# Two-layer token mixer: attention, short convolution and gated linear attention

A Trainium2 kernel in raw Bass, and a series of changes to it. Each change is traced through the code, then its result is given.

Each engine runs its own instruction stream, and counted semaphores order the streams; some of them start at `SEED`. Per layer, DVE splits weight tiles, PE projects them into `psP`, and ACT stores the results to `proj_dram` while modulation sums pass through `psT` into `mod_raw`. After a `fence`, attention runs per key head and query head, and a further `fence` opens the loop over `PAIRS` of gated linear attention heads. Inside that loop PE interleaves eight fills, half products of the output projection left in `psT` or `psO`, which DVE scales by a column of `mod` and adds to `old`. Pool runs the convolution on tiles that SP loads into `cin`, and the second half of the output projection follows the last fence of the layer.

## The inputs

The reference program's inputs, by name, type and shape:

~~~text
x_prompt: float32 [1, 128, 2048]
x_sample: float32 [1, 512, 2048]
cache_k: float32 [1, 2, 128, 2, 128]
cache_v: float32 [1, 2, 128, 2, 128]
state_gla: float32 [1, 2, 2, 4, 64, 128]
c: float32 [1, 2048]
c_ctx: float32 [2048]
w_mod: float32 [2, 2048, 6144]
b_mod: float32 [2, 6144]
norm_w: float32 [2, 2048]
w_in: float32 [2, 2048, 6176]
q_norm_w: float32 [2, 128]
k_norm_w: float32 [2, 128]
conv_w: float32 [2, 3, 512]
gla_a_up: float32 [2, 2, 16, 256]
gla_a_bias: float32 [2, 2, 256]
gla_norm_w: float32 [2, 128]
w_out: float32 [2, 2048, 2048]
final_norm_w: float32 [2048]
~~~

## The kernel

This version passes the check below. Parts that the changes do not touch are left out, as marked.

~~~python
from contextlib import ExitStack
import numpy as np
import concourse.bass as bass
from concourse import mybir
F32 = mybir.dt.float32
F32R = mybir.dt.float32r
ALU = mybir.AluOpType
ACT = mybir.ActivationFunctionType
AX = mybir.AxisListType
P = 128
SEQ, DEC, PAST = 128, 512, 128
TOK = DEC + SEQ
TT = TOK // P
DEPTH = 2
D = 2048
KT = D // P
HD = 128
HEADS, KVH = 8, 2
GROUP = HEADS // KVH
KEYS = DEC + PAST
CH = 64
NCH = TOK // CH
DEC_CH = DEC // CH
GLA_H, DK, DV, RANK = 4, 64, 128, 16
PAIRS = GLA_H // 2
TAU = 16.0
GRID_W = 64
EPS = 1e-6
ATT_W, KV_W, CONV_W, GKW, GVW = HEADS * HD, KVH * HD, D // 4, GLA_H * DK, GLA_H * DV
CONV_T = CONV_W // P
SIZES = [ATT_W, KV_W, KV_W, ATT_W, CONV_W, CONV_W, CONV_W, CONV_W, GKW, GKW, GVW, GVW]
T_AQ, T_AK, T_AV, T_AG, T_CH, T_CB, T_CC, T_CG, T_GQ, T_GK, T_GV, T_GG, T_LR = [
    int(x) // P for x in np.cumsum([0] + SIZES)]
RUNS = [(T_AQ, (T_AG - T_AQ) // 2, False), (T_GQ, (T_GG - T_GQ) // 2, False), (T_AG, (T_CH - T_AG) // 2, True),
        (T_GG, (T_LR - T_GG) // 2, True)]
RUN_PAIRS = sum(n for _, n, _ in RUNS)
IN_PAIRS = RUN_PAIRS + HEADS
FENCES = 4
OUT_PAIRS = KT // 2
HALF_K = KT // 2
assert HEADS == HALF_K
MOD_T = 3 * KT
MOD_N = 512
MOD_CHUNKS = 2 * D // MOD_N
GATE_STEP, NEXT_STEP = KT // RUN_PAIRS, 2 * KT // RUN_PAIRS
MOD_STEP = GATE_STEP + NEXT_STEP
def mod_step(l):
    return MOD_STEP if l + 1 < DEPTH else GATE_STEP
FILL = KT // PAIRS
LR_W = 2 * RANK
R_BMOD, R_NORM, R_Q, R_K = 0, MOD_T, MOD_T + KT, MOD_T + KT + 1
R_CONV = R_K + 1
R_ABIAS = R_CONV + 3 * CONV_T
R_GNORM = R_ABIAS + 2 * PAIRS
ROWS = R_GNORM + 1
HALF = TOK // 2
AT = 512 - HALF
CLAMP = 40.0 * TAU
STATES = DEC_CH + 1 + SEQ // CH + 1
def state_at(z, chunk):
    if chunk < DEC_CH:
        return chunk if z == 0 else DEC_CH - 1 - chunk
    n = chunk - DEC_CH
    return DEC_CH + 1 + (n if z == 0 else SEQ // CH - 1 - n)
STEPS = [(n, DEC_CH - 1 - n) for n in range(DEC_CH - 1)] + [(DEC_CH + n, NCH - 1 - n) for n in range(SEQ // CH)]
NAMES = """gla_lr_in x_part0 x_part1 rows_in x_in consts_in rows_turned vecs_ready head_ready embed_turned x_taken x_squared
# ... lines 67 to 77 left out
SEED = 1
SEEDED = """x_acc x_part0 x_part1 conv_out wmod_used0 wmod_used1 wmod_used2 wmod_used3 split0 split1 mod_half mod_acc
# ... lines 80 to 82 left out
def backbone(nc, io):
    with ExitStack() as ctx:
        def sb(name, shape, dtype=F32, stack=ctx):
            return stack.enter_context(nc.sbuf_tensor(name, shape, dtype))
        s = {name: ctx.enter_context(nc.semaphore(name)) for name in NAMES}
        proj_dram = nc.dram_tensor("proj_scratch", [T_LR + 1, P, TOK], F32)
        x_dram = nc.dram_tensor("x_scratch", [P, KT, TOK], F32)
# ... lines 90 to 110 left out
            def ps_(name, shape, dtype=F32, stack=proj_space):
                return sb(name, shape, dtype, stack)
# ... lines 113 to 115 left out
                def mx(name, shape, dtype=F32, stack=mixers):
                    return sb(name, shape, dtype, stack)
# ... lines 118 to 161 left out
        psP = [ctx.enter_context(nc.psum_tensor(f"psP{i}", [P, 1024], F32)) for i in range(2)]
        psT = ctx.enter_context(nc.psum_tensor("psT", [P, 1024], F32))
        psO = ctx.enter_context(nc.psum_tensor("psO", [P, 1024], F32))
        FIRST, SECOND = IN_PAIRS, IN_PAIRS + OUT_PAIRS
        per_layer = IN_PAIRS + 2 * OUT_PAIRS
        block = ctx.enter_context(nc.Block())
        def fill_place(f):
            return psT if f in (1, 3, 7) else psO
        def fence(eng, n):
            eng.drain().then_inc(s["phase_over"], 1)
            eng.wait_ge(s["phase_over"], 4 * n)
        @block.sync
        def _(sp):
# ... lines 175 to 192 left out
            def weight_pair(w, first, i, occ):
                for slot in range(2):
                    sp.wait_ge(s[f"split{slot}"], occ + i + SEED)
                    sp.dma_start(raw[slot][:], w[:, :, bass.ds((i * 2 + slot) * P + first * P, P)])\
                        .then_inc(s[f"raw_in{slot}"], 16)
# ... lines 198 to 215 left out
            for l in range(DEPTH):
# ... lines 217 to 256 left out
                def half_weights(half, j, i, base):
                    sp.wait_ge(s[f"split{j % 2}"], occ + base + i + SEED)
                    sp.dma_start(raw[j % 2][:, 0:HALF_K, :], w_out[:, half * HALF_K:(half + 1) * HALF_K,
                                                                   bass.ds(i * (2 * P) + j % 2 * P, P)])\
                        .then_inc(s[f"raw_in{j % 2}"], 16)
                def old_x(j, i):
                    sp.dma_start(old[j % 2][:], x_dram[:, bass.ds(i * 2 + j % 2, 1), :].rearrange("p a t -> p (a t)"))\
                        .then_inc(s[f"old_in{j % 2}"], 16)
                def conv_in(j):
                    sp.wait_ge(s["conv_out"], 2 * (j + l * CONV_T) + SEED)
                    for m, first in enumerate((T_CH, T_CB, T_CC)):
                        sp.dma_start(cin[:, m, :], proj_dram[j + first]).then_inc(s["conv_in"], 16)
                def fill_in(j):
                    if j >= 2:
                        half_weights(0, j, j // 2, FIRST)
                    sp.wait_ge(s[f"x_part{j % 2}"], 16 * (l * OUT_PAIRS + j // 2) + SEED)
                    old_x(j, j // 2)
# ... lines 274 to 277 left out
                for pr in range(PAIRS):
# ... lines 279 to 297 left out
                    fill_in(FILL * pr + 2)
                    sp.dma_start(gg[:], proj_dram[pr * 2 + T_GG:pr * 2 + T_GG + 2].rearrange("a p t -> p a t"))\
                        .then_inc(s["gla_in"], 16)
                    fill_in(FILL * pr + 3)
                    sp.dma_start(cgate[:, 2 * pr:2 * pr + 2], proj_dram[T_CG + 2 * pr:T_CG + 2 * pr + 2]
                                 .rearrange("a p t -> p a t")).then_inc(s["cg_in"], 16)
                    conv_in(2 * pr)
                    for f in range(4, FILL):
                        fill_in(FILL * pr + f)
                        if f == FILL // 2:
                            conv_in(2 * pr + 1)
                    if pr + 1 < PAIRS:
                        fill_in(FILL * (pr + 1))
                        fill_in(FILL * (pr + 1) + 1)
                for j in range(2):
                    half_weights(1, j, 0, SECOND)
                for j in range(2):
                    sp.wait_ge(s[f"x_part{j}"], 16 * (l + 1) * OUT_PAIRS + SEED)
                for j in range(2):
# ... lines 317 to 328 left out
        def _(pe):
            def spread(out, lhsT, rhs, start=True, stop=True):
                pe.matmul(out[:, 0:512], lhsT, rhs[:, 0:512], start=start, stop=stop)
                return pe.matmul(out[:, 512:TOK], lhsT, rhs[:, 512:TOK], start=start, stop=stop)
            pe.wait_ge(s["ones_set"], 1)
            pe.wait_ge(s["consts_in"], 16 * 2)
            pe.wait_ge(s["rows_in"], 16 * 10)
            pe.transpose(psO[:, 0:3 * KT], head_rows[:], ident[0:3 * KT, 0:3 * KT]).then_inc(s["rows_turned"], 1)
            pe.transpose(psT[:, 0:ROWS], rows[0:ROWS, :], ident[0:ROWS, 0:ROWS]).then_inc(s["rows_turned"], 1)
            pe.wait_ge(s["x_in"], 16 * TT)
            for k in range(KT):
# ... lines 340 to 344 left out
            for l in range(1, DEPTH):
                pe.wait_ge(s["rows_in"], 16 * (10 + 7 * l))
                pe.wait_ge(s["vecs_ready"], l)
                pe.transpose(psT[:, 0:ROWS], rows[0:ROWS, :], ident[0:ROWS, 0:ROWS]).then_inc(s["rows_turned"], 1)
            pe.wait_ge(s["head_ready"], 1)
            pe.wait_ge(s["vecs_ready"], DEPTH)
            with pe.Fori(0, MOD_CHUNKS // 2) as i:
                for half in range(2):
                    if half == 0:
                        pe.wait_ge(s["mod_taken"], i + SEED)
                    for q in range(4):
                        pe.wait_ge(s[f"wmod_in{q}"], i * 32 + (half * 16 + 16))
# ... lines 357 to 381 left out
            def pair(i, occ, operand=None, done=0):
                for slot in range(2):
                    pe.wait_ge(s[f"split{slot}"], i + occ + 1 + SEED)
                    pe.wait_ge(s[f"taken{slot}"], i + occ + SEED)
                    project(slot, operand if slot == 0 else None, done).then_inc(s[f"tile_done{slot}"], 1)
# ... lines 387 to 413 left out
            def mod_sums(l, u):
                pe.wait_ge(s["mod_acc"], u + l * RUN_PAIRS + 1 + SEED)
                pe.wait_ge(s["mod_taken"], u + l * RUN_PAIRS + MOD_CHUNKS // 2 + SEED)
                for n in range(mod_step(l)):
                    for v in range(2):
                        mm = pe.matmul(psT[:, 2 * n + v:2 * n + v + 1], macc[:, v, n * P:(n + 1) * P],
                                       ones[:, 0:1], start=True, stop=True)
                mm.then_inc(s["mod_summed"], 1)
            for l in range(DEPTH):
# ... lines 423 to 437 left out
                with pe.Fori(0, KVH) as g:
# ... lines 439 to 441 left out
                    pe.wait_ge(s["gated"], hd0 + SEED)
                    spread(psO, ones[:], ksq).then_inc(s["k_stat"], 1)
                    pe.wait_ge(s["k_normed"], kv + 1 + SEED)
                    pe.matmul(psO[:, 0:DEC], rotate[:], kn[:, 0:DEC], start=True, stop=True).then_inc(s["k_rot"], 1)
                    pe.wait_ge(s["v_in"], kv * 16 + 16)
                    pe.wait_ge(s["ck_in"], kv * 16 + 16)
# ... lines 448 to 466 left out
                        def turn(i):
                            pe.wait_ge(s["probs_scaled"], hd * TT + i + 1)
                            pe.wait_ge(s["pt_copied"], hd * TT + i + SEED)
                            for j in range(KEYS // P if i < TT - 1 else 1):
                                mm = pe.transpose(psT[:, j * P:(j + 1) * P], probs[i % 2][:, j * P:(j + 1) * P], ident[:])
                            mm.then_inc(s["prob_turned"], 1)
# ... lines 473 to 497 left out
                                      start=(j == 0), stop=(j == TT - 1))
                        pe.matmul(psO[:, DEC:TOK], vals[:, TT - 1, :], probs_p[:], start=True, stop=True)\
                            .then_inc(s["pv_done"], 1)
                fence(pe, FENCES * l + 3)
                with pe.Fori(0, PAIRS) as pr:
                    gp = pr + l * PAIRS
                    def fill(*tiles):
                        for f in tiles:
                            n = pr * (FILL // 2) + (f // 2 + occ + FIRST)
                            if f == 3:
                                pe.wait_ge(s["g_tok"], gp * 4 + 2 + SEED)
                            if f == 7:
                                pe.wait_ge(s["g_ovar"], gp * 2 + 2 + SEED)
                            done = {5: ("taken0", n + 1 + SEED), 6: ("taken1", n + SEED)}
                            half_tile(f, fill_place(f), n, done.get(f, (f"taken{f % 2}", n + SEED)),
                                      l * KT if f == 0 else None)
                    fill(0, 1)
                    pe.wait_ge(s["gla_lr_in"], gp * 16 * 3 + 16 * 3)
                    pe.wait_ge(s["g_out"], gp * 2 + SEED)
                    for z in range(2):
                        spread(psP[z], aup[:, z, :], lr).then_inc(s["g_logit"], 1)
                    pe.wait_ge(s["taken1"], pr * (FILL // 2) + (occ + FIRST + 1 + SEED))
                    pe.wait_ge(s["gla_in"], gp * 16 * 6 + 16 * 6)
                    for hh in range(2):
                        pe.wait_ge(s["g_tok"], gp * 4 + hh + SEED)
                        for i in range(TT):
                            mm = pe.transpose(psT[:, i * P:(i + 1) * P], gv[:, hh, i * P:(i + 1) * P], ident[:])
# ... lines 525 to 531 left out
                            pe.wait_ge(s["g_z"], gp * 2 + 2)
                        for z in range(2):
                            for hh in range(2):
                                part = slice(hh * DK, (hh + 1) * DK)
                                mm = pe.matmul(psP[i % 2][:, hh * 512 + z * P:][:, 0:P],
                                               kt_[part, z, i * P:(i + 1) * P], qt[part, z, i * P:(i + 1) * P],
                                               start=True, stop=True)
                        mm.then_inc(s["g_att"], 1)
                    pe.wait_ge(s["g_hat"], gp * 4 + 4)
                    pe.wait_ge(s["taken1"], pr * (FILL // 2) + (occ + FIRST + 2 + SEED))
                    for z in range(2):
                        pe.wait_ge(s["g_tok"], gp * 4 + 2 + z + SEED)
                        for i in range(TT):
                            mm = pe.transpose(psT[:, i * P:(i + 1) * P], gm[:, z, i * P:(i + 1) * P], ident[:])
                        mm.then_inc(s["g_turned"], 1)
                    pe.wait_ge(s["g_tok"], gp * 4 + 4 + SEED)
                    pe.wait_ge(s["g_masked"], gp * TT + TT)
                    for n, (fwd, bwd) in enumerate(STEPS):
                        if n >= 2:
# ... lines 551 to 572 left out
                    for hh in range(2):
                        pe.wait_ge(s["g_osq"], gp * 2 + hh + 1)
                        pe.wait_ge(s["g_ovar"], gp * 2 + hh + SEED)
                        spread(psT, ones[:], stage[hh]).then_inc(s["g_ostat"], 1)
                    fill(6, 7)
                fence(pe, FENCES * l + 4)
# ... lines 579 to 585 left out
            fence(pe, FENCES * DEPTH + 1)
            spread(psO, ones[:], sq_sum).then_inc(s["stat_summed"], 1)
            for k in range(KT):
                pe.wait_ge(s["y_scaled"], k + 1)
# ... lines 590 to 595 left out
        def _(act):
            act.wait_ge(s["rows_turned"], 1)
            act.activation(head[:], psO[:, 0:3 * KT], ACT.Copy).then_inc(s["head_ready"], 1)
            act.wait_ge(s["head_ready"], 1)
            act.activation(cond[:].rearrange("p k v -> p v k"), head[:, 0:2 * KT].rearrange("p (v k) -> p v k", v=2),
                           ACT.Silu).then_inc(s["head_ready"], 1)
            act.wait_ge(s["rows_turned"], 2)
            act.activation(vecs[:, 0, :], psT[:, 0:ROWS], ACT.Copy).then_inc(s["vecs_ready"], 1)
            for k in range(KT):
                act.wait_ge(s["embed_turned"], k + 1)
                act.activation(xf[:, k, :], psP[k % 2][:, 0:TOK], ACT.Copy).then_inc(s["x_taken"], 1)
            for l in range(1, DEPTH):
                act.wait_ge(s["rows_turned"], l + 2)
                act.activation(vecs[:, l, :], psT[:, 0:ROWS], ACT.Copy).then_inc(s["vecs_ready"], 1)
            with act.Fori(0, MOD_CHUNKS // 2) as i:
                for half in range(2):
# ... lines 612 to 615 left out
                act.activation(mod_raw[:, 0, bass.ds(i * (2 * MOD_N // P), 2 * MOD_N // P), :].rearrange("p a b -> p (a b)"),
                               psO[:, 0:4 * MOD_N // P], ACT.Copy).then_inc(s["mod_taken"], 1)
            def ln_exp(src, tmp, out, ready, n, ln_sem, exp_sem):
                act.wait_ge(s[ready], n + (SEED if ready in SEEDED else 0))
                act.activation(tmp, src, ACT.Ln).then_inc(s[ln_sem], 1)
                act.wait_ge(s[ln_sem], n)
                act.activation(out, tmp, ACT.Exp, scale=-0.5).then_inc(s[exp_sem], 1)
            for l in range(DEPTH):
                occ = l * per_layer
                fence(act, FENCES * l + 1)
                ln_exp(r_a[:], rstd[:], r_b[:], "stat_var", l + 1, "stat_ln", "stat_exp")
                act.wait_ge(s["mod_ready"], 2 * l + 1)
                with act.Fori(0, KT // 2) as i:
                    for slot in range(2):
                        act.wait_ge(s[f"scaled{slot}"], i + l * KT // 2 + 1)
                        for v, part in ((0, slice(0, DEC)), (1, slice(DEC, TOK))):
                            a = act.activation(stage[slot][:, part], xt[slot][:, part], ACT.Identity,
                                               bias=mod[:, bass.ds(i * 2 + slot, 1), v:v + 1].rearrange("p a b -> p (a b)"),
                                               scale=mod_a[:, bass.ds(i * 2 + slot, 1), v:v + 1].rearrange("p a b -> p (a b)"))
                            a.then_inc(s[f"shifted{slot}"], 1)
                        act.wait_ge(s[f"shifted{slot}"], i * 2 + l * KT + 2)
# ... lines 637 to 640 left out
                for run, (first, pairs, gate) in enumerate(RUNS):
                    with act.Fori(0, pairs) as i:
                        for slot in range(2):
                            act.wait_ge(s[f"stored{slot}"], i * 16 + (before + l * IN_PAIRS) * 16 + SEED)
                            act.wait_ge(s[f"tile_done{slot}"], i + occ + before + 1 + SEED)
                            act.activation(stage[slot][:], psP[slot][:, AT:AT + TOK], ACT.Silu if gate else ACT.Copy)\
                                .then_inc(s[f"taken{slot}"], 1)
                            act.wait_ge(s[f"taken{slot}"], i + occ + before + 1 + SEED)
                            act.dma_start(proj_dram[bass.ds(i * 2 + (slot + first), 1)].rearrange("a p t -> p (a t)"),
                                          stage[slot][:]).then_inc(s[f"stored{slot}"], 16)
                        act.wait_ge(s["mod_summed"], i + before + l * RUN_PAIRS + 1 + SEED)
                        m = act.activation(mod_raw[:, l, bass.ds((i + before) * GATE_STEP + 2 * KT, GATE_STEP), :]
                                           .rearrange("p a b -> p (a b)"), psT[:, 0:2 * GATE_STEP], ACT.Copy)
                        if l + 1 < DEPTH:
                            m = act.activation(mod_raw[:, l + 1, bass.ds((i + before) * NEXT_STEP, NEXT_STEP), :]
                                               .rearrange("p a b -> p (a b)"), psT[:, 2 * GATE_STEP:2 * MOD_STEP], ACT.Copy)
                        m.then_inc(s["mod_taken"], 1)
                    before += pairs
                for slot in range(2):
                    act.wait_ge(s[f"stored{slot}"], 16 * (IN_PAIRS * l + RUN_PAIRS) + SEED)
                act.wait_ge(s["lr_done"], l + 1)
                act.activation(stage[0][0:LR_W, :], psP[0][0:LR_W, AT:AT + TOK], ACT.Copy).then_inc(s["lr_taken"], 1)
                act.wait_ge(s["lr_taken"], l + 1)
                act.dma_start(proj_dram[T_LR, 0:LR_W, :], stage[0][0:LR_W, :]).then_inc(s["lr_stored"], 16)
                act.wait_ge(s["lr_stored"], 16 * (l + 1))
                fence(act, FENCES * l + 2)
                with act.Fori(0, KVH) as g:
# ... lines 668 to 674 left out
                    act.wait_ge(s["kv_stored"], kv * 32 + SEED)
                    act.activation(newk[:], psT[:, 0:P], ACT.Copy).then_inc(s["kv_ready"], 1)
                    act.activation(keys[:, DEC:KEYS], psT[:, P:2 * P], ACT.Copy).then_inc(s["kv_ready"], 1)
                    act.activation(vals[:, 0:TT, :], psT[:, 2 * P:2 * P + TOK].rearrange("p (a b) -> p a b", b=P), ACT.Copy)\
                        .then_inc(s["kv_ready"], 1)
# ... lines 680 to 686 left out
                    with act.Fori(0, GROUP) as h:
# ... lines 688 to 693 left out
                        def prob(i):
                            width = KEYS if i < TT - 1 else SEQ
                            act.wait_ge(s["nm_ready"], hd * TT + i + 1)
                            act.wait_ge(s["prob_turned"], hd * TT + max(i - 1, 0) + SEED)
                            act.activation(probs[i % 2][:, 0:width], psP[1][:, 0:width], ACT.Exp,
                                           bias=nm[:, i:i + 1], scale=qs[:, i:i + 1], accum_out=sums[:, i:i + 1])\
                                .then_inc(s["probs_made"], 1)
                        def take(i):
                            act.wait_ge(s["prob_turned"], hd * TT + i + 1 + SEED)
                            if i < TT - 1:
                                act.activation(probs_t[:, :, i * P:(i + 1) * P],
                                               psT[:, 0:KEYS].rearrange("p (a b) -> p a b", b=P), ACT.Copy)\
                                    .then_inc(s["pt_copied"], 1)
                            else:
                                act.activation(probs_p[:], psT[:, 0:P], ACT.Copy).then_inc(s["pt_copied"], 1)
                        def take_tile(slot):
                            n = g * GROUP + h
                            act.wait_ge(s[f"stored{slot}"], n * 16 + (RUN_PAIRS + l * IN_PAIRS) * 16 + SEED)
                            act.wait_ge(s[f"tile_done{slot}"], n + occ + RUN_PAIRS + 1 + SEED)
                            act.activation(stage[slot][:], psP[0][:, AT:AT + TOK], ACT.Copy).then_inc(s[f"taken{slot}"], 1)
                            act.wait_ge(s[f"taken{slot}"], n + occ + RUN_PAIRS + 1 + SEED)
                            act.dma_start(proj_dram[bass.ds(n * 2 + (slot + T_CH), 1)].rearrange("a p t -> p (a t)"),
                                          stage[slot][:]).then_inc(s[f"stored{slot}"], 16)
# ... lines 717 to 735 left out
                    def keep_sum(f):
                        act.wait_ge(s[f"taken{f % 2}"], pr * (FILL // 2) + (f // 2 + occ + FIRST + 1 + SEED))
                        act.dma_start(x_dram[:, bass.ds(pr * FILL + f, 1), :].rearrange("p a t -> p (a t)"), old[f % 2][:])\
                            .then_inc(s[f"x_part{f % 2}"], 16)
# ... lines 740 to 799 left out
        def _(dve):
# ... lines 801 to 810 left out
            def refine(out, v, r0, tmp, exp_sem, n, step_sem, base, scale=None):
                dve.wait_ge(s[exp_sem], n)
                dve.scalar_tensor_tensor(tmp, r0, -0.5, r0, ALU.mult, ALU.mult).then_inc(s[step_sem], 1)
                dve.wait_ge(s[step_sem], base + 1)
                dve.tensor_tensor(tmp, tmp, v, ALU.mult).then_inc(s[step_sem], 1)
                dve.wait_ge(s[step_sem], base + 2)
                return dve.scalar_tensor_tensor(out, tmp, 1.5, r0, ALU.add, ALU.mult)
            def split(slot, i, occ, whole):
                dve.wait_ge(s[f"raw_in{slot}"], (i + occ) * 16 + 16)
                dve.wait_ge(s[f"tile_done{slot}"], i + occ + SEED)
                dve.tensor_copy(high[slot][:], raw[slot][:]).then_inc(s[f"high{slot}"], 1)
                dve.wait_ge(s[f"high{slot}"], i + whole + 1)
                dve.tensor_tensor(low[slot][:], raw[slot][:], high[slot][:].bitcast(F32), ALU.subtract)\
                    .then_inc(s[f"split{slot}"], 1)
# ... lines 825 to 834 left out
            def split_half(j, n, whole):
                slot, part = j % 2, slice(j // 2 % 2 * HALF_K, (j // 2 % 2 + 1) * HALF_K)
                dve.wait_ge(s[f"raw_in{slot}"], n * 16 + 16)
                dve.wait_ge(s[f"tile_done{slot}"], n - 1 + SEED)
                dve.tensor_copy(high[slot][:, part], raw[slot][:, 0:HALF_K]).then_inc(s[f"high{slot}"], 1)
                dve.wait_ge(s[f"high{slot}"], whole + 1)
                dve.tensor_tensor(low[slot][:, part], raw[slot][:, 0:HALF_K], high[slot][:, part].bitcast(F32),
                                  ALU.subtract).then_inc(s[f"split{slot}"], 1)
            def mix_low(at):
                with dve.Fori(0, HALF_K) as k:
                    dve.wait_ge(s["mix_high"], k + (at + 1))
                    dve.tensor_tensor(operand_low[:, bass.ds(k, 1), :], xf[:, bass.ds(k + at % KT, 1), :],
                                      operand_high[:, bass.ds(k, 1), :].bitcast(F32), ALU.subtract)\
                        .then_inc(s["mix_split"], 1)
            def add_product(dst, product, j, tile, n, loaded):
                slot = j % 2
                dve.wait_ge(s[f"tile_done{slot}"], n + 1 + SEED)
                dve.wait_ge(s[f"old_in{slot}"], loaded * 16 + 16)
                for v, part in ((0, slice(0, DEC)), (1, slice(DEC, TOK))):
                    m = dve.scalar_tensor_tensor(dst(part), product[:, AT:AT + TOK][:, part],
                                                 mod[:, bass.ds(tile + 2 * KT, 1), v:v + 1].rearrange("p a b -> p (a b)"),
                                                 old[slot][:, part], ALU.mult, ALU.add)
                m.then_inc(s[f"taken{slot}"], 1)
            def mod_tiles(l, i):
                u, width = i + l * RUN_PAIRS, mod_step(l) * P
                dve.wait_ge(s["mod_summed"], u + SEED)
                for n in range(KT):
                    hf, k = n // (KT // 2), n % (KT // 2)
                    if k == 0:
                        loads = 2 if l + 1 < DEPTH else 1
                        dve.wait_ge(s[f"mraw_in{hf}"], i * (16 * loads) + (l * RUN_PAIRS * 32 + 16 * loads))
                    for v in range(2):
                        c = cond[:, n, v:v + 1]
                        if n == 0:
                            m = dve.tensor_scalar(macc[:, v, 0:width], mraw[hf][:, k, 0:width], c, None, ALU.mult)
                        else:
                            if v == 0:
                                dve.wait_ge(s["mod_step0"], u * (KT - 1) + n + SEED)
                            elif n == KT // 2:
                                dve.wait_ge(s["mod_half"], u + 1 + SEED)
                            else:
                                dve.wait_ge(s["mod_step1"], u * (KT - 2) + (n if n < KT // 2 else n - 1) + SEED)
                            m = dve.scalar_tensor_tensor(macc[:, v, 0:width], mraw[hf][:, k, 0:width], c,
                                                         macc[:, v, 0:width], ALU.mult, ALU.add)
                        if v == 0 and n < KT - 1:
                            m.then_inc(s["mod_step0"], 1)
                        elif v == 1 and n == KT // 2 - 1:
                            m.then_inc(s["mod_half"], 1)
                        elif v == 1 and n == KT - 1:
                            m.then_inc(s["mod_acc"], 1)
                        elif v == 1:
                            m.then_inc(s["mod_step1"], 1)
            for l in range(DEPTH):
                occ = l * per_layer
                whole = l * (RUN_PAIRS + 2 * OUT_PAIRS)
                split(0, 0, occ, whole)
                fence(dve, FENCES * l + 1)
                dve.wait_ge(s["mod_taken"], MOD_CHUNKS // 2 + l * RUN_PAIRS + SEED)
                dve.wait_ge(s["vecs_ready"], DEPTH)
                dve.tensor_tensor(mod[:, 0:2 * KT], mod_raw[:, l, 0:2 * KT], vecs[:, l, R_BMOD:R_BMOD + 2 * KT].unsqueeze(2)
                                  .to_broadcast([P, 2 * KT, 2]), ALU.add).then_inc(s["mod_added"], 1)
                dve.wait_ge(s["mod_added"], l + 1)
                dve.scalar_tensor_tensor(mod_a[:], mod[:, KT:2 * KT, :], 1.0, vecs[:, l, R_NORM:R_NORM + KT].unsqueeze(2)
                                         .to_broadcast([P, KT, 2]), ALU.add, ALU.mult).then_inc(s["mod_ready"], 1)
                dve.wait_ge(s["stat_summed"], l + 1)
                dve.tensor_scalar(r_a[:], psO[:, 0:TOK], 1.0 / D, EPS, ALU.mult, ALU.add).then_inc(s["stat_var"], 1)
                refine(rstd[:], r_a[:], r_b[:], sq_sum[:], "stat_exp", l + 1, "stat_rs", 3 * l)\
                    .then_inc(s["stat_rs"], 1)
                dve.wait_ge(s["stat_rs"], 3 * l + 3)
                with dve.Fori(0, KT // 2) as i:
# ... lines 905 to 923 left out
                dve.wait_ge(s["lr_in"], 16 * (l + 1))
                dve.wait_ge(s["tile_done0"], occ + RUN_PAIRS + SEED)
                dve.tensor_copy(high[0][:, :, 0:LR_W], raw[0][:, :, 0:LR_W]).then_inc(s["lr_split"], 1)
                dve.wait_ge(s["lr_split"], 2 * l + 1)
# ... lines 928 to 934 left out
                with dve.Fori(0, KVH) as g:
                    kv = g + l * KVH
                    hd0 = g * GROUP + l * HEADS
                    dve.wait_ge(s["k_stat"], kv + 1 + SEED)
                    dve.tensor_scalar(r_a[:], psO[:, 0:TOK], 1.0 / HD, EPS, ALU.mult, ALU.add).then_inc(s["k_var"], 1)
                    refine(rstd[:], r_a[:], r_b[:], ksq[:], "k_exp", kv + 1, "k_n", kv * 3).then_inc(s["k_n"], 1)
                    dve.wait_ge(s["k_n"], kv * 3 + 3)
                    dve.wait_ge(s["kv_turned"], kv + SEED)
                    dve.scalar_tensor_tensor(kn[:], kraw[:], vecs[:, l, R_K:R_K + 1], rstd[:], ALU.mult, ALU.mult)\
                        .then_inc(s["k_normed"], 1)
                    dve.wait_ge(s["k_rot"], kv + 1)
                    dve.tensor_tensor(t2[:], psO[:, 0:DEC], sin[:], ALU.mult).then_inc(s["k_r"], 1)
                    dve.wait_ge(s["k_normed"], kv + 1 + SEED)
                    dve.tensor_tensor(t1[:], kn[:, 0:DEC], cos[:], ALU.mult).then_inc(s["k_r"], 1)
                    dve.tensor_copy(keys[:, KEYS:], kn[:, DEC:TOK]).then_inc(s["k_r"], 1)
                    dve.wait_ge(s["k_r"], kv * 3 + 3)
                    dve.tensor_tensor(keys[:, 0:DEC], t1[:], t2[:], ALU.add).then_inc(s["k_roped"], 1)
                    with dve.Fori(0, GROUP) as h:
                        hd = h + hd0
                        n = g * GROUP + h + (occ + RUN_PAIRS)
                        dve.wait_ge(s["q_in"], hd * 16 + 16)
                        dve.tensor_scalar(qw[:], qraw[:], vecs[:, l, R_Q:R_Q + 1], None, ALU.mult).then_inc(s["q_scaled"], 1)
                        dve.wait_ge(s["q_scaled"], hd + 1 + SEED)
                        dve.tensor_tensor(t1[:], qw[:, 0:DEC], cos[:], ALU.mult).then_inc(s["q_r"], 1)
                        split_quarter(1, 0, n, hd)
                        dve.wait_ge(s["q_rot"], hd + 1 + SEED)
                        dve.tensor_tensor(t2[:], psO[:, 0:DEC], sin[:], ALU.mult).then_inc(s["q_r"], 1)
                        dve.tensor_scalar(qv[:], psO[:, TOK:TOK + TT], 1.0 / HD, EPS, ALU.mult, ALU.add)\
                            .then_inc(s["q_r"], 1)
                        dve.wait_ge(s["q_r"], hd * 3 + 3)
                        dve.tensor_tensor(qr[:], t1[:], t2[:], ALU.add).then_inc(s["q_roped"], 1)
                        split_quarter(1, 1, n, hd)
                        refine(inv[:], qv[:], qa[:], mx_[:], "q_exp", hd + 1, "q_n", hd * 3).then_inc(s["q_n"], 1)
# ... lines 968 to 978 left out
                        def scale_probs(i):
                            width = KEYS if i < TT - 1 else SEQ
                            dve.wait_ge(s["probs_made"], hd * TT + i + 1 + SEED)
                            dve.reciprocal(inv[:, i:i + 1], sums[:, i:i + 1]).then_inc(s["inv_ready"], 1)
                            dve.wait_ge(s["inv_ready"], hd * TT + i + 1)
                            dve.tensor_scalar(probs[i % 2][:, 0:width], probs[i % 2][:, 0:width], inv[:, i:i + 1], None,
                                              ALU.mult).then_inc(s["probs_scaled"], 1)
# ... lines 986 to 990 left out
                                split_quarter(0, i - 2, n + 1, hd)
                            scale_probs(i)
                        split_quarter(0, 3, n + 1, hd)
                        dve.wait_ge(s["pv_done"], hd + 1 + SEED)
                        dve.wait_ge(s["ag_in"], hd * 16 + 16)
                        dve.tensor_tensor(xf[:, bass.ds(g * GROUP + h, 1), :].rearrange("p a b -> p (a b)"),
                                          psO[:, 0:TOK], ag[:], ALU.mult).then_inc(s["gated"], 1)
                fence(dve, FENCES * l + 3)
                dve.memset(aup[:], 0.0).then_inc(s["aup_clear"], 1)
                dve.wait_ge(s["mod_taken"], MOD_CHUNKS // 2 + (l + 1) * RUN_PAIRS + SEED)
                dve.tensor_tensor(mod[:, 2 * KT:], mod_raw[:, l, 2 * KT:], vecs[:, l, R_BMOD + 2 * KT:R_BMOD + MOD_T]
                                  .unsqueeze(2).to_broadcast([P, KT, 2]), ALU.add).then_inc(s["mod_ready"], 1)
                mix_low(l * KT)
                dve.wait_ge(s["mod_ready"], 2 * l + 2)
                with dve.Fori(0, PAIRS) as pr:
                    gp = pr + l * PAIRS
                    def split_fill(*tiles):
                        for f in tiles:
                            i = pr * (FILL // 2) + f // 2
                            split_half(f, i + (occ + FIRST), i + (whole + RUN_PAIRS))
                    def add_fill(f):
                        i = pr * (FILL // 2) + f // 2
                        add_product(lambda part: old[f % 2][:, part], fill_place(f), f, pr * FILL + f, i + (occ + FIRST),
                                    i + l * KT)
                    split_fill(1)
                    add_fill(0)
                    split_fill(2)
                    add_fill(1)
                    dve.wait_ge(s["g_z"], gp * 2 + 2)
                    dve.tensor_scalar(gm[:], gz[:], 0.0, None, ALU.min).then_inc(s["g_min"], 1)
                    dve.wait_ge(s["g_min"], gp + 1)
                    dve.scalar_tensor_tensor(gz[:].rearrange("p a b -> p (a b)"), gm[:].rearrange("p a b -> p (a b)"), 2.0,
# ... lines 1023 to 1067 left out
                    for i in range(TT):
                        dve.wait_ge(s["g_att"], gp * TT + i + 1)
                        dve.tensor_tensor(att_m.rearrange("p h z t -> p h (z t)"),
                                          psP[i % 2][:].rearrange("p (h t) -> p h t", h=2)[:, :, 0:2 * P],
                                          pair_mask[:].unsqueeze(1).to_broadcast([P, 2, 2 * P]), ALU.mult).then_inc(s["g_masked"], 1)
                        dve.wait_ge(s["g_masked"], gp * TT + i + 1)
                        dve.tensor_tensor(att_s[:, i], att_m[:, :, 0], att_m[:, :, 1], ALU.add).then_inc(s["g_summed"], 1)
                        dve.wait_ge(s["g_summed"], gp * TT + i + 1)
                    add_fill(4)
# ... lines 1077 to 1085 left out
                                added = (psT, psP[1])[n % 2][part, ch % 2 * 512 + hh * DV:][:, 0:DV]
                                if at == DEC_CH + 1:
                                    m = dve.tensor_copy(states[part, z, at + 1, :], added)
                                else:
                                    m = dve.scalar_tensor_tensor(states[part, z, at + 1, :], states[part, z, at, :],
                                                                 small[part, z, 1, ch:ch + 1], added, ALU.mult, ALU.add)
                                m.then_inc(s["g_state"], 1)
                    split_fill(7)
                    add_fill(5)
                    def spread_taken(hh):
                        dve.wait_ge(s["g_ostat"], gp * 2 + hh + 1)
                        dve.tensor_scalar(r_a[:], psT[:, 0:TOK], 1.0 / DV, EPS, ALU.mult, ALU.add).then_inc(s["g_ovar"], 1)
                    spread_taken(0)
                    for hh in range(2):
                        n = gp * 2 + hh
                        refine(rstd[:], r_a[:], r_b[:], sq_sum[:], "g_oexp", n + 1, "g_on", n * 3).then_inc(s["g_on"], 1)
                        dve.wait_ge(s["g_on"], n * 3 + 3)
                        dve.scalar_tensor_tensor(stage[hh][:], psP[hh][:, 0:TOK], vecs[:, l, R_GNORM:R_GNORM + 1], rstd[:],
                                                 ALU.mult, ALU.mult).then_inc(s["g_normed"], 1)
                        dve.wait_ge(s["g_normed"], n + 1)
                        if hh == 0:
                            spread_taken(1)
                        dve.tensor_tensor(xf[:, bass.ds(pr * 2 + (KT - GLA_H + hh), 1), :].rearrange("p a b -> p (a b)"),
                                          stage[hh][:], gg[:, hh, :], ALU.mult).then_inc(s["g_out"], 1)
                        add_fill(6 + hh)
                    split_fill(8)
                fence(dve, FENCES * l + 4)
                mix_low(l * KT + HALF_K)
                def finish(i, last=False):
                    for f in range(4):
                        if not (last and f == 3):
                            after = i * 2 + (f + 1) // 2
                            split_half(f + 1, after + (occ + SECOND), after + (whole + RUN_PAIRS + OUT_PAIRS))
                        add_product(lambda part: xf[:, bass.ds(i * 4 + f, 1), part].rearrange("p a b -> p (a b)"),
                                    psP[f % 2], f, i * 4 + f, i * 2 + (f // 2 + occ + SECOND),
                                    i * 2 + (f // 2 + l * KT + OUT_PAIRS))
# ... lines 1122 to 1125 left out
            dve.wait_ge(s["stat_summed"], DEPTH + 1)
            dve.tensor_scalar(r_a[:], psO[:, 0:TOK], 1.0 / D, EPS, ALU.mult, ALU.add).then_inc(s["stat_var"], 1)
            refine(rstd[:], r_a[:], r_b[:], sq_sum[:], "stat_exp", DEPTH + 1, "stat_rs", 3 * DEPTH).then_inc(s["stat_rs"], 1)
            dve.wait_ge(s["stat_rs"], 3 * DEPTH + 3)
            for k in range(KT):
# ... lines 1131 to 1133 left out
        def _(pool):
            for name in SEEDED:
                pool.sem_inc(s[name], SEED)
            for l in range(DEPTH):
# ... lines 1138 to 1142 left out
                with pool.Fori(0, CONV_T) as j:
# ... lines 1144 to 1153 left out
                    def tap(t, dst):
                        return pool.tensor_tensor(dst, cu[:, t:t + TOK + 1],
                                                  vecs[:, l, bass.ds(j + (R_CONV + t * CONV_T), 1)]
                                                  .to_broadcast([P, TOK + 1]), ALU.mult)
                    tap(0, ct[0][:]).then_inc(s["conv_t"], 1)
                    tap(1, ct[1][:]).then_inc(s["conv_t"], 1)
                    pool.wait_ge(s["conv_t"], n * 2 + 2)
                    pool.tensor_tensor(ct[0][:], ct[0][:], ct[1][:], ALU.add).then_inc(s["conv_sum"], 1)
                    pool.wait_ge(s["conv_sum"], n * 3 + 1)
                    tap(2, ct[1][:]).then_inc(s["conv_sum"], 1)
                    pool.wait_ge(s["conv_sum"], n * 3 + 2)
                    pool.tensor_tensor(ct[0][:], ct[0][:], ct[1][:], ALU.add).then_inc(s["conv_sum"], 1)
                    pool.wait_ge(s["conv_sum"], n * 3 + 3)
                    for at, part in ((0, slice(0, DEC)), (1 + DEC, slice(DEC, TOK))):
# ... lines 1168 to 1180 left out
_INS = ["x_prompt", "x_sample", "cache_k", "cache_v", "state_gla", "c", "c_ctx", "w_mod", "b_mod", "norm_w", "w_in",
        "q_norm_w", "k_norm_w", "conv_w", "gla_a_up", "gla_a_bias", "gla_norm_w", "w_out", "final_norm_w"]
_OUTS = {"y_prompt": (1, SEQ, D), "y_sample": (1, DEC, D), "new_k": (1, DEPTH, SEQ, KVH, HD),
# ... lines 1184 to 1207 left out
def kernel(**inputs):
# ... lines 1209 to 1214 left out
    for name, a in given.items():
        arrays[f"in_{name}_dram"] = a
        io[name] = nc.dram_tensor(f"in_{name}_dram", a.shape, mybir.dt.from_np(a.dtype), kind="ExternalInput").ap()
    for name, shape in _OUTS.items():
        io[name] = nc.dram_tensor(f"out_{name}_dram", shape, F32, kind="ExternalOutput").ap()
# ... lines 1220 to 1223 left out
~~~

## The check

Each version is built for the chip and then run in the instruction-level simulator with its race detector on. The run must end, and the outputs must be finite and agree with the reference within bounds. A version can fail by a data race (a PSUM bank conflict among them), a semaphore race, a deadlock, NaN or inf, wrong values, a read of memory that it has not written, or a refusal by the build. The simulator fills memory that was never written with NaN and refuses most reads of bytes that still belong to an earlier tile.

## Change 1, to the kernel above

~~~diff
--- before.py
+++ after.py
@@ -874,8 +874,8 @@
                                 dve.wait_ge(s["mod_half"], u + 1 + SEED)
                             else:
                                 dve.wait_ge(s["mod_step1"], u * (KT - 2) + (n if n < KT // 2 else n - 1) + SEED)
-                            m = dve.scalar_tensor_tensor(macc[:, v, 0:width], mraw[hf][:, k, 0:width], c,
-                                                         macc[:, v, 0:width], ALU.mult, ALU.add)
+                            m = dve.scalar_tensor_tensor(macc[:, v, :], mraw[hf][:, k, :], c,
+                                                         macc[:, v, :], ALU.mult, ALU.add)
                         if v == 0 and n < KT - 1:
                             m.then_inc(s["mod_step0"], 1)
                         elif v == 1 and n == KT // 2 - 1:
@@ -891,8 +891,8 @@
                 fence(dve, FENCES * l + 1)
                 dve.wait_ge(s["mod_taken"], MOD_CHUNKS // 2 + l * RUN_PAIRS + SEED)
                 dve.wait_ge(s["vecs_ready"], DEPTH)
-                dve.tensor_tensor(mod[:, 0:2 * KT], mod_raw[:, l, 0:2 * KT], vecs[:, l, R_BMOD:R_BMOD + 2 * KT].unsqueeze(2)
-                                  .to_broadcast([P, 2 * KT, 2]), ALU.add).then_inc(s["mod_added"], 1)
+                dve.tensor_tensor(mod[:], mod_raw[:, l], vecs[:, l, R_BMOD:R_BMOD + MOD_T].unsqueeze(2)
+                                  .to_broadcast([P, MOD_T, 2]), ALU.add).then_inc(s["mod_added"], 1)
                 dve.wait_ge(s["mod_added"], l + 1)
                 dve.scalar_tensor_tensor(mod_a[:], mod[:, KT:2 * KT, :], 1.0, vecs[:, l, R_NORM:R_NORM + KT].unsqueeze(2)
                                          .to_broadcast([P, KT, 2]), ALU.add, ALU.mult).then_inc(s["mod_ready"], 1)
~~~

The change widens the accumulating steps of `mod_tiles` from `0:width` to the full rows of `macc` and `mraw`, and makes the first add of each layer fill all of `mod`. Two things are to be checked: whether every column of `mod_raw[:, l]` has been written when the `mod_taken` wait lets that add run, and whether the columns of `macc` and `mraw` past `width` are safe to read.

Before layer 0, ACT's modulation loop makes `MOD_CHUNKS // 2` = 4 trips, each writing 8 columns of `mod_raw[:, 0]` and raising `mod_taken` once. That fills columns 0 to 31 and gives 4 + `SEED`, the count DVE waits for at `l` = 0. Columns 32 to 47 come from ACT's copies at `(i + before) * GATE_STEP + 2 * KT`, which stand behind `act.wait_ge(s["mod_ready"], 2 * l + 1)`. DVE raises `mod_ready` only after the widened add. The add reads all 48 columns, so its last 16 are unwritten.

In `mod_tiles`, `width` is 384 in layer 0 and 128 in layer 1. `mod_sums` in layer 1 multiplies only columns 0 to 127, so the extra sums go unused, but that alone does not make the columns past `width` safe to read. `mod_tiles` is defined just ahead of the layer loop and first called after the add.

The gate add after the third fence rewrites `mod[:, 2 * KT:]` before `add_product` reads it, so a chip would not be harmed. The check refuses the read of unwritten `mod_raw` itself.

Verdict: it reads memory that it has not written, or goes out of bounds.

Result: the version read memory that it had not written, or went out of bounds.

~~~text
RuntimeError: Attempt to read data for sbuf tensor mod_raw (id: 14) accessed memory that's partially uninitialized
~~~

## Change 2, to the kernel above

This one passes the check and is taken as given; a later change starts from it.

~~~diff
--- before.py
+++ after.py
@@ -304,7 +304,7 @@
                     conv_in(2 * pr)
                     for f in range(4, FILL):
                         fill_in(FILL * pr + f)
-                        if f == FILL // 2:
+                        if f == FILL - 2:
                             conv_in(2 * pr + 1)
                     if pr + 1 < PAIRS:
                         fill_in(FILL * (pr + 1))
@@ -538,7 +538,6 @@
                                                start=True, stop=True)
                         mm.then_inc(s["g_att"], 1)
                     pe.wait_ge(s["g_hat"], gp * 4 + 4)
-                    pe.wait_ge(s["taken1"], pr * (FILL // 2) + (occ + FIRST + 2 + SEED))
                     for z in range(2):
                         pe.wait_ge(s["g_tok"], gp * 4 + 2 + z + SEED)
                         for i in range(TT):
@@ -624,7 +623,7 @@
                 occ = l * per_layer
                 fence(act, FENCES * l + 1)
                 ln_exp(r_a[:], rstd[:], r_b[:], "stat_var", l + 1, "stat_ln", "stat_exp")
-                act.wait_ge(s["mod_ready"], 2 * l + 1)
+                act.wait_ge(s["mod_ready"], l + 1)
                 with act.Fori(0, KT // 2) as i:
                     for slot in range(2):
                         act.wait_ge(s[f"scaled{slot}"], i + l * KT // 2 + 1)
~~~

## Change 3, to the kernel above

~~~diff
--- before.py
+++ after.py
@@ -304,7 +304,7 @@
                     conv_in(2 * pr)
                     for f in range(4, FILL):
                         fill_in(FILL * pr + f)
-                        if f == FILL // 2:
+                        if f == FILL - 2:
                             conv_in(2 * pr + 1)
                     if pr + 1 < PAIRS:
                         fill_in(FILL * (pr + 1))
~~~

The change moves SP's second `conv_in` of each pair from after `fill_in` of fill `FILL // 2` to after that of fill `FILL - 2`. Two things are to be checked: whether the `split` and `x_part` waits now ahead of it can be met without that convolution step, and whether the loads into `cin` still follow its last use and reach Pool in the order that `conv_in` counts.

`fill_in(FILL * pr + 5)` waits for `split1` at `occ + FIRST + 4 * pr + 2 + SEED` and `x_part1` at 16 * (8 * l + 4 * pr + 2) + `SEED`; fill 6 waits on slot 0 with 3 in place of 2. These counts need fills 3 and 4 split and stored. `split_half` raises `split` after `raw_in`, `tile_done` and `high`; `keep_sum` raises `x_part` after `taken`, which `add_product` raises on `tile_done` and `old_in`. The weights and old rows of fills 3 and 4 are issued by their own `fill_in`, still ahead of the moved call, as is the `gg` load. The fills take half 0 of `w_out`, matching `mix_low(l * KT)` over `xf` tiles 0 to 7, which the heads wrote. The waits are thus fed without the later `cin` loads.

`conv_in(j)` carries its own wait for `conv_out` at `2 * (j + l * CONV_T) + SEED`, which moves with its three loads. The calls still run j = 0, 1, 2, 3 per layer, each adding 3 * 16 = 48 to `conv_in`. The reuse of `cin` and Pool's count per step keep the same order.

Verdict: it passes the check.

Result: the version passed the check.

## Change 4, on top of change 2

~~~diff
--- before.py
+++ after.py
@@ -304,7 +304,7 @@
                     conv_in(2 * pr)
                     for f in range(4, FILL):
                         fill_in(FILL * pr + f)
-                        if f == FILL - 2:
+                        if f == FILL // 2:
                             conv_in(2 * pr + 1)
                     if pr + 1 < PAIRS:
                         fill_in(FILL * (pr + 1))
@@ -647,13 +647,10 @@
                             act.wait_ge(s[f"taken{slot}"], i + occ + before + 1 + SEED)
                             act.dma_start(proj_dram[bass.ds(i * 2 + (slot + first), 1)].rearrange("a p t -> p (a t)"),
                                           stage[slot][:]).then_inc(s[f"stored{slot}"], 16)
-                        act.wait_ge(s["mod_summed"], i + before + l * RUN_PAIRS + 1 + SEED)
-                        m = act.activation(mod_raw[:, l, bass.ds((i + before) * GATE_STEP + 2 * KT, GATE_STEP), :]
-                                           .rearrange("p a b -> p (a b)"), psT[:, 0:2 * GATE_STEP], ACT.Copy)
                         if l + 1 < DEPTH:
-                            m = act.activation(mod_raw[:, l + 1, bass.ds((i + before) * NEXT_STEP, NEXT_STEP), :]
-                                               .rearrange("p a b -> p (a b)"), psT[:, 2 * GATE_STEP:2 * MOD_STEP], ACT.Copy)
-                        m.then_inc(s["mod_taken"], 1)
+                            act.wait_ge(s["mod_summed"], i + before + l * RUN_PAIRS + 1 + SEED)
+                            act.activation(mod_raw[:, l + 1, bass.ds((i + before) * MOD_STEP, MOD_STEP), :].rearrange("p a b -> p (a b)"),
+                                           psT[:, 0:2 * MOD_STEP], ACT.Copy).then_inc(s["mod_taken"], 1)
                     before += pairs
                 for slot in range(2):
                     act.wait_ge(s[f"stored{slot}"], 16 * (IN_PAIRS * l + RUN_PAIRS) + SEED)
~~~

The change moves the second `conv_in` back to `FILL // 2` and replaces ACT's two copies into `mod_raw` by one `MOD_STEP` copy into layer `l + 1`, made only when that layer exists. Two things are to be checked: whether each layer's `mod_raw` columns receive the sums that belong to them before DVE reads them, and whether `mod_taken` reaches every count that PE and DVE wait for.

In each of layer 0's 16 trips `mod_sums` leaves three sums per condition in `psT`: the first is layer 0's gate, the other two belong to layer 1. The new copy puts all six `psT` columns at `(i + before) * MOD_STEP` of `mod_raw[:, l + 1]`, so layer 1 receives columns 0 to 47. `mod_raw[:, 0]` holds columns 0 to 31 from the loop ahead of the layers, and its columns 32 to 47 lose their writer. After `fence(dve, FENCES * l + 3)`, DVE's gate add reads `mod_raw[:, l, 2 * KT:]`, which at `l` = 0 is exactly those 16 columns.

`mod_taken` does not hold that add back: 4 trips and 16 copies give 20 + `SEED`, the count it waits for. It reads memory that was never written.

Layer 1 holds two further faults. Its scale and shift columns are mixed with layer 0's gate sums, and `l + 1 < DEPTH` is false there, so `mod_taken` stays at 20 + `SEED` while PE's second `mod_sums` waits for 21 + `SEED`. Both lie behind layer 0's gate add.

Verdict: it reads memory that it has not written, or goes out of bounds.

Result: the version read memory that it had not written, or went out of bounds.

~~~text
RuntimeError: Attempt to read data for sbuf tensor mod_raw (id: 14) accessed memory that's uninitialized
~~~
